# A change to a kernel

A Trainium2 kernel in Tile for eight cores. Each change is traced through the code before it is run; then its result is given, and at the end why.

## The inputs

From the reference program:

~~~python
D_MODEL = 1024
BATCH = 1
SEQ = 512
DEPTH = 1
CHUNK = 64
N_HEADS = 8
HEAD_DIM = 64
D_ATTN = N_HEADS * HEAD_DIM
LEFT_CHUNKS = 8
BAND = (LEFT_CHUNKS + 1) * CHUNK
REL_CLIP = 128
N_REL = 2 * REL_CLIP + 1
D_CONV = D_MODEL // 2
CONV_W = 31
N_BRANCH = 2
D_IN = 2 * D_CONV + 3 * D_ATTN + N_BRANCH * D_MODEL
PEER_HEADS = 8
PEER_NKEYS = 128
PEER_N = PEER_NKEYS * PEER_NKEYS
PEER_DQ = 256
PEER_DH = PEER_DQ // 2
PEER_TOPK = 16
PEER_BLOCK = 128
EPS = 1e-6
NEG_INF = -1e30
kernel_name = 'hybrid_conv_chunkattn_peer_adaln'
_drawn_inputs = setup_float32
def setup_float32(seed: int = 0) -> dict:
    key = jax.random.key(0)
    ks = jax.random.split(key, 24)
    f32 = jnp.float32
    def nrm(k, shape, scale):
        return jax.random.normal(k, shape, f32) * scale
    L, D = DEPTH, D_MODEL
    return {
        'x': nrm(ks[0], (BATCH, SEQ, D), 1.0),
        'c': nrm(ks[1], (BATCH, D), 1.0),
        'w_ada': nrm(ks[2], (L, D, 6 * D), 0.5 * D ** -0.5),
        'b_ada': nrm(ks[3], (L, 6 * D), 0.02),
        'norm1_g': 1.0 + nrm(ks[4], (L, D), 0.1),
        'norm2_g': 1.0 + nrm(ks[5], (L, D), 0.1),
        'w_in': nrm(ks[6], (L, D, D_IN), D ** -0.5),
        'conv_dw': nrm(ks[7], (L, CONV_W, D_CONV), CONV_W ** -0.5),
        'conv_b': nrm(ks[8], (L, D_CONV), 0.02),
        'conv_ln_g': 1.0 + nrm(ks[9], (L, D_CONV), 0.1),
        'conv_ln_b': nrm(ks[10], (L, D_CONV), 0.02),
        'w_conv_out': nrm(ks[11], (L, D_CONV, D), D_CONV ** -0.5),
        'q_norm_g': 1.0 + nrm(ks[12], (L, HEAD_DIM), 0.1),
        'k_norm_g': 1.0 + nrm(ks[13], (L, HEAD_DIM), 0.1),
        'rel_bias': nrm(ks[14], (L, N_HEADS, N_REL), 0.5),
        'w_attn_out': nrm(ks[15], (L, D_ATTN, D), D_ATTN ** -0.5),
        'w_out': nrm(ks[16], (L, D, D), D ** -0.5),
        'peer_wq': nrm(ks[17], (L, D, PEER_HEADS * PEER_DQ), D ** -0.5),
        'peer_keys': nrm(ks[18], (L, PEER_HEADS, 2, PEER_NKEYS, PEER_DH), PEER_DH ** -0.5),
        'peer_u': nrm(ks[19], (L, PEER_N, D), D ** -0.5),
        'peer_v': nrm(ks[20], (L, PEER_N, D), PEER_HEADS ** -0.5),
    }
def setup_float32(seed=0):
    import zlib
    import numpy as np
    out = dict(_drawn_inputs(seed))
    spreads = {}
    factors = {'b_ada': 4.096,
     'norm1_g': 4.14,
     'norm2_g': 2.697,
     'conv_b': 8.0,
     'conv_ln_g': 4.216,
     'conv_ln_b': 23.077,
     'q_norm_g': 8.0,
     'k_norm_g': 8.0,
     'rel_bias': 4.995}
    for name, (base, spread) in spreads.items():
        noise = np.random.default_rng([zlib.crc32(name.encode()), seed]).standard_normal(out[name].shape)
        drawn = base * np.exp(spread * noise) if base else spread * noise
        out[name] = __import__('jax').numpy.asarray(drawn.astype(out[name].dtype))
    for name, factor in factors.items():
        out[name] = (out[name] * factor).astype(out[name].dtype)
    return out
def setup_inputs():
    return {k: jnp.asarray(v).astype(jnp.bfloat16) for k, v in setup_float32(0).items()}
~~~

## The kernel

This version passes the check below. Parts that the changes do not touch are left out, as marked.

~~~python
from concourse import mybir
import concourse.bass as bass
from concourse.masks import make_identity
BF = mybir.dt.bfloat16
F32 = mybir.dt.float32
U32 = mybir.dt.uint32
ALU = mybir.AluOpType
AF = mybir.ActivationFunctionType
AX = mybir.AxisListType
EN = mybir.EngineType
GROUPS = [list(range(8))]
EPS = 1e-6
# ... lines 13 to 19 left out
def kernel(tc, ins, outs):
    nc = tc.nc
    V, S, T, P, Q = nc.vector, nc.scalar, nc.tensor, nc.gpsimd, nc.sync
    def exchange(dst, src, **kw):
        red = "reduce" in kw
        with tc.collective(replica_groups=GROUPS, shared_outs=[dst], shared_ins=[src] if red else [], sems=1) as cc:
            (r,) = cc.sems
            inc = cc.remote_dma_broadcast_einops(dst, src, remote_sem=r, **kw)
            cc.wait_inc(r, inc, acquire=[dst], acquire_for_writing=[src] if red else [])
    def exchanges(*parts):
        with tc.collective(replica_groups=GROUPS, shared_outs=[p[0] for p in parts], sems=len(parts)) as cc:
            incs = []
            for (dst, src, kw), r in zip(parts, cc.sems):
                incs.append((r, cc.remote_dma_broadcast_einops(dst, src, remote_sem=r, **kw), dst))
            for r, inc, dst in incs:
                cc.wait_inc(r, inc, acquire=[dst])
    x, w_in = ins["x"], ins["w_in"]
    with tc.sbuf_pool(name="const", bufs=1) as cst, tc.sbuf_pool(name="big", bufs=1) as big, \
            tc.psum_pool(name="ps", bufs=8) as psp, tc.tile_pool(name="dr", bufs=1, space=bass.MemoryType.DRAM) as drp, \
            tc.manual_schedule(engines={EN.PE, EN.Activation, EN.DVE, EN.SP, EN.Pool}):
        def bank(dt=F32):
            return psp.tile([128, 512] if dt == F32 else [128, 1024], dt, tag="b", name="b")
        wa = big.tile([128, 16384], BF, tag="r1", name="xa")
        xt = wa[:, 6144:10240].rearrange("p (t n) -> p t n", t=4)
        wab = wa[:, 10240:12288].rearrange("p (b n) -> p b n", b=8)
        wqkv = wa[:, 12288:13824].rearrange("p (b n) -> p b n", b=8)
        wgt = wa[:, 13824:15872].rearrange("p (b n) -> p b n", b=8)
        wad = [wa[:, 0:2048].rearrange("p (b n) -> p b n", b=8), wa[:, 2048:6144].rearrange("p (b n) -> p b n", b=8)]
        ust = big.tile([128, 16, 1024], BF, tag="r2", name="ust")
        wy = big.tile([128, 16, 1024], BF, tag="wv", name="wy")
        wco, wao, wot = wy[:, 0:4, :], wy[:, 4:8, :], wy[:, 8:16, :]
        wqh = cst.tile([128, 8, 256], BF, name="wqh")
        keyT = cst.tile([128, 2, 128], BF, name="keyT")
        fr = tc.sbuf_pool(name="front", bufs=1)
# ... lines 54 to 59 stand in the diff
        S.activation(out=dmy[:], in_=epst[:], func=AF.Tanh)
        brows = frp.tile([72, 128], BF, name="brows")
        rows_of = lambda n: ins[n][0, :].rearrange("(b p) -> b p", p=128)
        S.dma_start(out=brows[0:48, :], in_=rows_of("b_ada"))
        S.dma_start(out=brows[48:56, :], in_=rows_of("norm1_g"))
        ident = cst.tile([128, 128], BF, name="ident")
        make_identity(nc, ident[:])
        rb = frp.tile([1, 257], BF, name="rb")
        cw = frp.tile([16, 2, 64], BF, name="cw")
        P.memset(cw[:], 0.0)
        def load_x(t):
            Q.dma_start(out=xt[:, t, :], in_=x[0, 128 * t:128 * t + 128, :])
        def load_ada(h):
            w = 256 + 256 * h
# ... lines 74 to 84 stand in the diff
            Q.dma_start(out=dst, in_=w_in[0, :, bass.ds(pid * n + base, n)].rearrange("(b p) n -> p b n", p=128))
        for j in range(2):
            wcol(wqkv[:, :, 64 * j:64 * j + 64], 1024 + 512 * j, 64)
        qkg = frp.tile([128, 2, 64], BF, name="qkg")
        for j, n in enumerate(("q_norm_g", "k_norm_g")):
            P.dma_start(out=qkg[:, j, :], in_=ins[n][0:1, :].to_broadcast([128, 64]))
        P.dma_start(out=brows[56:64, :], in_=rows_of("norm2_g"))
        P.dma_start(out=brows[64:68, :], in_=rows_of("conv_ln_g"))
        P.dma_start(out=brows[68:72, :], in_=rows_of("conv_ln_b"))
        cbrow = frp.tile([1, 64], BF, name="cbrow")
        xo = frp.tile([64, 1024], BF, name="xo")
# ... lines 96 to 104 stand in the diff
            Q.dma_start(out=mb[:], in_=bass.AP(fap.tensor, fap.offset, [[1, 128], [1, 512]]))
            load_ada(1)
            Q.dma_start(out=cbrow[:], in_=ins["conv_b"][0:1, bass.ds(pid * 64, 64)])
            load_u(0)
            Q.dma_start(out=wao, in_=ins["w_attn_out"][0].rearrange("(b p) n -> p b n", p=128))
            Q.dma_start(out=wco, in_=ins["w_conv_out"][0].rearrange("(b p) n -> p b n", p=128))
# ... lines 111 to 117 stand in the diff
        def loads_b():
            load_u(2)
            Q.dma_start(out=wqh[:], in_=ins["peer_wq"][0, :, bass.ds(pid * 256, 256)].rearrange("(b p) n -> p b n", p=128))
            Q.dma_start(out=kst[:], in_=ins["peer_keys"][0, bass.ds(pid, 1)].rearrange("h z k d -> k (h z) d"))
            load_u(3)
        identf = cst.tile([128, 128], F32, name="identf")
        V.tensor_copy(out=identf[:], in_=ident[:])
        flip = cst.tile([128, 128], BF, name="flip")
        P.memset(flip[:], 0.0)
        P.affine_select(out=flip[:], in_=flip[:], compare_op=ALU.not_equal, fill=1.0, base=-127,
                        pattern=[[1, 128]], channel_multiplier=1)
        onesf = cst.tile([128, 128], F32, name="onesf")
        V.memset(onesf[:], 1.0)
        onesb = cst.tile([128, 128], BF, name="onesb")
        V.memset(onesb[:], 1.0)
        meanb = cst.tile([128, 128], BF, name="meanb")
        V.memset(meanb[:], 1.0 / 1024)
        mhalf = cst.tile([128, 1], F32, name="mhalf")
        V.memset(mhalf[:], -0.5)
        cf = frp.tile([128, 3, 8], F32, name="cf")
        chl = frp.tile([128, 8, 2], BF, name="chl")
        S.activation(out=cf[:, 0, :], in_=ccol[:], func=AF.Tanh, scale=0.5)
        S.activation(out=dmy[:], in_=epst[:], func=AF.Sqrt)
        V.scalar_tensor_tensor(out=cf[:, 1, :], in0=cf[:, 0, :], scalar=1.0, in1=ccol[:], op0=ALU.add, op1=ALU.mult)
        V.tensor_scalar(out=cf[:, 2, :], in0=cf[:, 1, :], scalar1=0.5, scalar2=None, op0=ALU.mult)
        V.tensor_copy(out=chl[:, :, 0], in_=cf[:, 2, :])
        V.tensor_tensor(out=chl[:, :, 1], in0=cf[:, 2, :], in1=chl[:, :, 0], op=ALU.subtract)
        fdr = drp.tile([1, 640], BF, name="fdr")
        mb = frp.tile([128, 512], BF, name="mb")
        frow = frp.tile([1, 640], BF, name="frow")
        def bias_row():
            V.tensor_copy(out=frow[:, 0:384], in_=rb[:, 256:257].to_broadcast([1, 384]))
            pc, pf = bank(BF), bank()
            rc = frp.tile([128, 2], BF, name="rc")
            for k in range(2):
                T.transpose(pc[:, 2 * k:2 * k + 1], rb[:, 128 - 128 * k:256 - 128 * k], ident[0:1, 0:1])
            V.tensor_copy(out=rc[:], in_=pc[:, 0:4].rearrange("p (a b) -> p a b", b=2)[:, :, 0])
            for k in range(2):
                T.matmul(pf[0:1, 128 * k:128 * k + 128], lhsT=rc[:, k:k + 1], rhs=flip[:], start=True, stop=True)
            V.tensor_copy(out=frow[:, 384:640], in_=pf[0:1, 0:256])
        f1 = tc.sbuf_pool(name="f1", bufs=1)
        f1p = f1.__enter__()
        ss = frp.tile([128, 4], F32, name="ss")
        rs = frp.tile([128, 3, 4], F32, name="rs")
        rh = frp.tile([128, 4], BF, name="rh")
# ... lines 163 to 169 stand in the diff
                    S.activation(out=junk[:], in_=xt[:, t, :], func=AF.Square, accum_out=ss[:, t:t + 1])
            r = slice(t0, t1)
            S.activation(out=rs[:, 0, r], in_=ss[:, r], func=AF.Sqrt, scale=1.0 / 1024, bias=epst[:])
            V.reciprocal(out=rs[:, 0, r], in_=rs[:, 0, r])
# ... lines 174 to 179 stand in the diff
        def modcols(h):
            n = 2 + 2 * h
            pm = bank()
            for k in range(n):
                for b in range(8):
                    T.matmul(pm[:, 2 * k:2 * k + 2], lhsT=wad[h][:, b, 128 * k:128 * k + 128], rhs=chl[:, b, :], start=b == 0, stop=b == 7)
            mc = frp.tile([128, n], F32, name="mc%d" % h)
            V.tensor_reduce(out=mc[:], in_=pm[:, 0:2 * n].rearrange("p (k z) -> p k z", z=2), axis=AX.X, op=ALU.add)
            return mc
        xrs = []
        def scaled(b, r):
            if b == len(xrs):
                xrs.append(bank())
# ... lines 193 to 217 stand in the diff
        mod = cst.tile([128, 48], F32, name="mod")
# ... lines 219 to 224 stand in the diff
            copier = [V.tensor_copy, V.tensor_copy, P.tensor_copy, S.copy, V.tensor_copy, P.tensor_copy, S.copy, V.tensor_copy]
            def wide(b):
                h32 = hp.tile([128, 512], F32, name="h32")
                S.activation(out=h32[:], in_=xrs[b][:], func=AF.Identity, scale=a1[:, b:b + 1], bias=mod[:, b:b + 1])
                h32s.append(h32)
            def low(b):
                for t in range(4):
                    T.matmul(pq[t][:, 0:128], lhsT=hls[b][:, 128 * t:128 * t + 128], rhs=wqkv[:, b, 0:128], start=False, stop=b == 7)
            hls = []
            for b in range(4):
                wide(b)
            pq = [bank() for _ in range(4)]
            copier[0](out=hh[:, 0, :], in_=h32s[0][:])
            for b in range(8):
                if b < 7:
                    copier[b + 1](out=hh[:, b + 1, :], in_=h32s[b + 1][:])
                hl = hp.tile([128, 512], BF, name="hl")
                hls.append(hl)
                V.tensor_tensor(out=hl[:], in0=h32s[b][:], in1=hh[:, b, :], op=ALU.subtract)
                for t in range(4):
                    T.matmul(pq[t][:, 0:192], lhsT=hh[:, b, 128 * t:128 * t + 128], rhs=wqkv[:, b, :], start=b == 0, stop=False)
# ... lines 246 to 251 left out
        qk = frp.tile([128, 4, 128], F32, name="qk")
        vv = frp.tile([128, 4, 64], BF, name="vv")
        ssq = frp.tile([128, 8], F32, name="ssq")
# ... lines 255 to 263 left out
        P.tensor_tensor(out=dtap[:], in0=id2[:].unsqueeze(1).to_broadcast([128, 16, 64]),
                        in1=wtap[:].unsqueeze(2).to_broadcast([128, 16, 64]), op=ALU.mult)
        iom = cst.tile([128, 128, 16], BF, name="iom")
        a2 = cst.tile([128, 8], F32, name="a2")
        ga1 = cst.tile([128, 8], F32, name="ga1")
        f2 = tc.sbuf_pool(name="f2", bufs=1, reuse_waits="tile")
        f2p = f2.__enter__()
        pab = [bank() for _ in range(2)]
        for j in (1, 0):
            for b in range(8):
                T.matmul(pab[j][:], lhsT=wab[:, b, 128 * j:128 * j + 128], rhs=hh[:, b, :], start=b == 0, stop=b == 7)
        qk8 = qk[:].rearrange("p t (a d) -> p (t a) d", a=2)
        V.tensor_tensor(out=sq[:, 4:8, :], in0=qk8[:, 4:8, :], in1=qk8[:, 4:8, :], op=ALU.mult)
        V.tensor_reduce(out=ssq[:, 4:8], in_=sq[:, 4:8, :], axis=AX.X, op=ALU.add)
        rq = f2p.tile([128, 4, 2], F32, name="rq")
        S.activation(out=rq[:].rearrange("p t a -> p (t a)"), in_=ssq[:], func=AF.Sqrt, scale=1.0 / 64, bias=epst[:])
        gq = f2p.tile([128, 64], F32, name="gq")
        V.scalar_tensor_tensor(out=gq[:], in0=qkg[:, 0, :], scalar=0.125, in1=qkg[:, 1, :], op0=ALU.mult, op1=ALU.mult)
        V.reciprocal(out=rq[:], in_=rq[:])
        u2 = frp.tile([128, 544], BF, name="u2")
        P.memset(u2[:], 0.0)
        tb = f1p.tile([128, 512], F32, tag="dg", name="tb")
        tb1 = f2p.tile([64, 512], F32, name="tb1")
        ta = f2p.tile([64, 512], F32, name="ta")
        S.activation(out=tb[:], in_=pab[1][:], func=AF.Tanh, scale=0.5)
        S.activation(out=tb1[:], in_=tb[0:64, :], func=AF.Identity, bias=onesf[0:64, 0:1])
        S.copy(out=ta[:], in_=pab[0][0:64, :])
        for t in range(4):
            S.copy(out=vv[:, t, :], in_=pq[t][:, 128:192])
        qn = f2p.tile([128, 2, 4, 64], F32, name="qn")
        hl5 = f2p.tile([128, 4, 5, 64], BF, name="hl5")
        qk4 = qk[:].rearrange("p t (a d) -> p t a d", a=2)
        P.tensor_tensor(out=qn[:, 0], in0=qk4[:, :, 0, :], in1=rq[:, :, 0:1].to_broadcast([128, 4, 64]), op=ALU.mult)
        P.tensor_copy(out=hl5[:, :, 0, :], in_=qn[:, 0])
        P.tensor_tensor(out=hl5[:, :, 1, :], in0=qn[:, 0], in1=hl5[:, :, 0, :], op=ALU.subtract)
        V.tensor_tensor(out=qn[:, 1], in0=qk4[:, :, 1, :], in1=gq[:].unsqueeze(1).to_broadcast([128, 4, 64]), op=ALU.mult)
        V.tensor_tensor(out=qn[:, 1], in0=qn[:, 1], in1=rq[:, :, 1:2].to_broadcast([128, 4, 64]), op=ALU.mult)
        V.tensor_copy(out=hl5[:, :, 2, :], in_=qn[:, 1])
        V.tensor_copy(out=hl5[:, :, 3, :], in_=hl5[:, :, 2, :])
        V.tensor_tensor(out=hl5[:, :, 4, :], in0=qn[:, 1], in1=hl5[:, :, 2, :], op=ALU.subtract)
        V.scalar_tensor_tensor(out=u2[64:128, 29:541], in0=tb[64:128, :], scalar=1.0, in1=pab[0][64:128, :], op0=ALU.add, op1=ALU.mult)
        gs = frp.tile([128, 2, 512], BF, name="gs")
        def gate(j):
            pg = bank()
            for b in range(8):
                T.matmul(pg[:], lhsT=wgt[:, b, 128 * j:128 * j + 128], rhs=hh[:, b, :], start=b == 0, stop=b == 7)
            S.activation(out=gs[:, j, :].rearrange("p (s t k) -> p s t k", s=8, t=4),
                         in_=pg[:].rearrange("p (t s k) -> p s t k", t=4, s=8), func=AF.Tanh, scale=0.5)
        gate(0)
        mc2 = modcols(1)
        modx2 = cst.tile([128, 8, 4], F32, name="modx2")
        P.tensor_tensor(out=u2[0:64, 30:542], in0=tb1[:], in1=ta[:], op=ALU.mult)
        qkT = f2p.tile([128, 3, 512], BF, name="qkT")
        for j in (1, 2, 0):
            w = 64 if j == 2 else 128
            pt = bank(BF)
            for t in range(4):
                T.transpose(pt[0:w, 128 * t:128 * t + 128], hl5[:, t, 2 * j:2 * j + w // 64, :].rearrange("p a d -> p (a d)"), ident[:])
# ... lines 322 to 334 stand in the diff
        pr = wa[:, 0:2048].rearrange("p (t n) -> p t n", t=4)
        st = f2p.tile([128, 4, 3], F32, name="st")
        pcv = bank()
        def conv(t):
            for p in range(16):
                T.matmul(pcv[:, 64 * t:64 * t + 64], lhsT=u2[:, 128 * t + 2 * p:128 * t + 2 * p + 128], rhs=dtap[:, p, :], start=p == 0, stop=False)
            T.matmul(pcv[:, 64 * t:64 * t + 64], lhsT=onesb[0:1, :], rhs=cbrow[:], start=False, stop=True)
        conv(0)
        def score(t):
            n = 128 * t + 128
            psc = bank()
            T.matmul(psc[:, 0:n], lhsT=qkT[:, 0, 128 * t:n], rhs=qkT[:, 1, 0:n], start=True, stop=False)
            T.matmul(psc[:, 0:n], lhsT=qkT[0:64, 0, 128 * t:n], rhs=qkT[0:64, 2, 0:n], start=False, stop=False)
            T.matmul(psc[:, 0:n], lhsT=flip[:], rhs=mb[:, 512 - n:512], start=False, stop=True)
            V.tensor_reduce(out=st[:, t, 0:1], in_=psc[:, 0:n], axis=AX.X, op=ALU.max, negate=True)
            S.activation(out=pr[:, t, 0:n], in_=psc[:, 0:n], func=AF.Exp, bias=st[:, t, 0:1], accum_out=st[:, t, 1:2])
        pT = wa[:, 6144:8192].rearrange("p (t k n) -> p t k n", t=4, k=4)
        def turn(t):
            pt = bank(BF)
            for k in range(t + 1):
                T.transpose(pt[:, 128 * k:128 * k + 128], pr[:, t, 128 * k:128 * k + 128], ident[:])
            V.tensor_copy(out=pT[:, t, 0:t + 1, :], in_=pt[:, 0:128 * t + 128].rearrange("p (k q) -> p k q", q=128))
        for t in range(4):
            score(t)
        conv(1)
        conv(2)
        turn(0)
        turn(1)
        conv(3)
        S.copy(out=send[:, 1], in_=pcv[:, 0:256].rearrange("p (t c) -> p t c", t=4))
        turn(2)
        turn(3)
        po = bank()
        for t in range(4):
            for k in range(t + 1):
                T.matmul(po[:, 64 * t:64 * t + 64], lhsT=pT[:, t, k, :], rhs=vv[:, k, :], start=k == 0, stop=k == t)
# ... lines 371 to 386 stand in the diff
        V.bn_stats(out=bns[:], in_=rc_)
# ... lines 388 to 423 stand in the diff
        V.tensor_tensor(out=vz[:], in0=pz[:, 0:256].rearrange("p (j l) -> p j l", j=4), in1=lnb(0), op=ALU.mult)
        V.tensor_tensor(out=vz[:], in0=vz[:], in1=lnb(1), op=ALU.add)
# ... lines 426 to 433 stand in the diff
        m1 = f2p.tile([128, 8, 64], F32, name="m1")
        m2 = f2p.tile([128, 8, 64], F32, name="m2")
        mg = f2p.tile([128, 8, 64], BF, name="mg")
        v8 = lambda t: t[:, 0:512].rearrange("p (d l) -> p d l", d=8)
# ... lines 438 to 444 stand in the diff
                T.matmul(pw[d // 4][:, 64 * (d % 4):64 * (d % 4) + 64], lhsT=wot[:, j, 128 * d:128 * d + 128], rhs=mg[:, j, :], start=j == 0, stop=j == 7)
        x1T = cst.tile([128, 8, 64], F32, name="x1T")
        bch = lambda t, n: t[:, 4 * n:4 * n + 4].unsqueeze(2).to_broadcast([128, 4, 64])
        s1 = f2p.tile([128, 8, 64], BF, name="s1")
        for n in range(2):
            h = slice(4 * n, 4 * n + 4)
# ... lines 451 to 457 stand in the diff
        for n in range(2):
            V.tensor_tensor(out=m2[:, 4 * n:4 * n + 4], in0=x1T[:, 4 * n:4 * n + 4], in1=bch(a2, n), op=ALU.mult)
        x1p = f2p.tile([128, 8, 4, 32], F32, name="x1p")
        P.memset(x1p[:], 0.0)
# ... lines 462 to 467 stand in the diff
        for n in range(2):
            h = slice(4 * n, 4 * n + 4)
            V.tensor_tensor(out=m1[:, h], in0=m2[:, h], in1=r2[:].unsqueeze(1).to_broadcast([128, 4, 64]), op=ALU.mult)
            V.tensor_tensor(out=h2[:, h], in0=m1[:, h], in1=mod[:, 24 + 4 * n:28 + 4 * n].unsqueeze(2).to_broadcast([128, 4, 64]), op=ALU.add)
# ... lines 472 to 484 stand in the diff
            for j in range(4):
                T.transpose(px[:, 128 * j:128 * j + 128], x1p[:, 4 * n + j].rearrange("p t k -> p (t k)"), identf[:])
            S.copy(out=x1k[:, 512 * n:512 * n + 512], in_=px[:])
        S.activation(out=dmy[:], in_=epst[:], func=AF.Gelu)
        f2.__exit__(None, None, None)
        fr.__exit__(None, None, None)
        with tc.sbuf_pool(name="ex", bufs=1, reuse_waits="tile") as ex, tc.sbuf_pool(name="lp", bufs=1, reuse_waits="tile") as lp:
            vt = big.tile([128, 16, 1024], BF, tag="wv", name="vt")
            P.tensor_copy(out=vt[0:1, 0, 0:1], in_=h2a[0:1, 0, 0, 0, 0:1])
            for i in range(0, 16, 4):
                Q.dma_start(out=vt[:, i:i + 4, :],
                            in_=ins["peer_v"][0, 128 * i:128 * i + 512, :].rearrange("(i j) d -> j i d", j=128))
            h2t = [h2a[:, b // 4, :, b % 4, :].rearrange("p r (t k) -> p t r k", t=4) for b in range(8)]
            qT = ex.tile([128, 2, 512], BF, name="qT")
            for z in range(2):
                pqq = bank()
                for b in range(8):
                    T.matmul(pqq[:], lhsT=wqh[:, b, 128 * z:128 * z + 128], rhs=h2t[b], start=b == 0, stop=b == 7)
                (S.copy if z else V.tensor_copy)(out=qT[:, z, :], in_=pqq[:])
            psc = []
            for g in range(2):
                ps = bank()
                for t in (2 * g, 2 * g + 1):
                    for z in range(2):
                        c = 256 * (t % 2) + 128 * z
                        T.matmul(ps[:, c:c + 128], lhsT=qT[:, z, 128 * t:128 * t + 128], rhs=keyT[:, z, :], start=True, stop=True)
                psc.append(ps)
# ... lines 512 to 515 left out
            def act(i):
                pa = bank()
                for b in range(8):
                    T.matmul(pa[:], lhsT=ut[:, b, i, :], rhs=h2t[b], start=b == 0, stop=b == 7)
                S.activation(out=A[:, i, :], in_=pa[:], func=AF.Gelu)
# ... lines 521 to 524 left out
            for a0, na, nb in rows:
                for q in range(na):
                    P.memset(stm[:, a0 + q, :], float(pos + nb * q))
                    P.memset(dsm[:, a0 + q, :], float(pos + nb * q - last))
                    last = pos + nb * q
                pos += na * nb
            def route(tiles, mid):
                nt = len(tiles)
                m = 2 * nt
                sv = lp.tile([128, m, 16], F32, name="sv")
                si = lp.tile([128, m, 16], U32, name="si")
                ws_ = [lp.tile([128, 128], F32, name="wk%d" % j, bufs=1) for j in range(m)]
# ... lines 537 to 548 left out
                cand = lp.tile([128, nt, 50], F32, name="cand")
                pos = 0
                for a0, na, nb in rows:
                    n = na * nb
                    V.tensor_tensor(out=cand[:, :, pos:pos + n].rearrange("p h (a b) -> p h a b", b=nb),
                                    in0=sv4[:, :, 0, a0:a0 + na].unsqueeze(3).to_broadcast([128, nt, na, nb]),
# ... lines 555 to 620 left out
            def onehots(t, lt, c):
                oi, oj = oh[:, t % 2, 0], oh[:, t % 2, 1]
                mid = lambda q: lt[:, q, 16 * c:16 * c + 16].unsqueeze(1).to_broadcast([128, 128, 16])
                V.tensor_tensor(out=oj, in0=iom[:], in1=mid(1), op=ALU.is_equal)
                V.tensor_tensor(out=oi, in0=iom[:], in1=mid(0), op=ALU.is_equal)
                V.tensor_tensor(out=oi, in0=oi, in1=mid(2), op=ALU.mult)
            def spread(t):
                oi, oj = oh[:, t % 2, 0], oh[:, t % 2, 1]
                for g in range(4):
                    pw = bank()
                    for q in range(4):
                        k = 4 * g + q
                        T.matmul(pw[:, 128 * q:128 * q + 128], lhsT=oj[:, :, k], rhs=oi[:, :, k], start=True, stop=True)
                    S.copy(out=xw[:, 0, t, :, :, 4 * g:4 * g + 4], in_=pw[:].rearrange("p (t c i) -> p c i t", t=4, c=8))
                f = lambda a: a.rearrange("p r i l -> p r (i l)")
                exchange(f(xw[:, 1, t]), f(xw[:, 0, t]), rearrange="R p S f -> S p R f")
            def gated(t):
                av = A[:, :, 128 * t:128 * t + 128].rearrange("p i (r k) -> p i r k", r=8)
                V.tensor_tensor(out=av, in0=av, in1=xw[:, 1, t].rearrange("p r i k -> p i r k"), op=ALU.mult)
            red = ex.tile([128, 1024], BF, name="red")
            fib = ex.tile([128, 1024], BF, name="fib")
            own = lambda a, t: a[32 * t:32 * t + 16, :]
            def down(t, n):
                acc = bank()
                for i in range(16):
                    T.matmul(acc[:], lhsT=A[:, i, 128 * t:128 * t + 128], rhs=vt[:, i, 512 * n:512 * n + 512], start=i == 0, stop=i == 15)
                return acc
            def reduced(t, accs, cols):
                part = lp.tile([128, 1024], BF, name="part", bufs=2)
                for c, acc in zip(cols, accs):
                    V.tensor_tensor(out=part[:, c:c + 512], in0=acc[:], in1=ga2[:, c:c + 512], op=ALU.mult)
                c = slice(cols[0], cols[-1] + 512)
                exchange(own(red, t)[:, c], part[:, c], reduce="R (S k) d -> S k d", op=ALU.add)
            def final(t, c0=0, c1=1024):
                c = slice(c0, c1)
                V.tensor_tensor(out=own(fib, t)[:, c], in0=own(red, t)[:, c], in1=own(x1k, t)[:, c], op=ALU.add)
                ev = every[32 * t:32 * t + 16, :, c]
                exchange(ev, own(fib, t)[:, c], repeat="R p f -> S p R f")
                Q.dma_start(out=outs[0][0, 128 * t:128 * t + 128, c].rearrange("(r k) d -> k r d", r=8), in_=ev)
            nxt = iter(range(16))
            acts = lambda n: [act(next(nxt)) for _ in range(n)]
# ... lines 662 to 665 left out
            every = big.tile([128, 8, 1024], BF, tag="ut", name="every")
# ... lines 667 to 674 left out
            onehots(2, lt, 2)
            spread(2)
            a01 = down(0, 1)
            gated(1)
            onehots(3, lt, 3)
            a10 = down(1, 0)
            reduced(0, [a00, a01], [0, 512])
            spread(3)
            a11 = down(1, 1)
            gated(2)
            final(0)
            a20 = down(2, 0)
            reduced(1, [a10, a11], [0, 512])
            a21 = down(2, 1)
            gated(3)
            final(1)
# ... lines 691 to 698 stand in the diff
~~~

## The check

Each version is built for the chip and then run in the instruction-level simulator with its race detector on. The run must end, and the outputs must be finite and agree with the reference within bounds. A version can fail by a data race, a semaphore race, a deadlock, NaN or inf, wrong values, a read of memory that it has not written, or a refusal by the build. The simulator fills memory that was never written with NaN and refuses most reads of bytes that still belong to an earlier tile. Tile gives a tile its slot at its first write; tiles of one tag take their slots in the order in which the code first writes them, while other ready work may be reordered; a deadlock over slots is found when the kernel is built. The race detector takes semaphore waits and drains, with what follows from them, as order. Queue order serves between TensorE's matmuls and transposes, except in the row-tile case below; on another engine it does not order a compute instruction's write after an earlier compute instruction's read, whatever the distance. It also counts as data races, when nothing orders them, two engines on one PSUM bank and 32-partition quadrant, reads included; two matmuls from different row tiles of one tiling mode into one bank and quadrant; and two Pool instructions in which different Q7 cores both read or both write the same 16 partitions, the cores being counted from each operand's start partition. A wait on an engine's compute instruction covers its earlier compute instructions. Most reads of SBUF or PSUM bytes last written under another tensor's name are refused, padding included.

## Change 1, to the kernel above

~~~diff
--- before.py
+++ after.py
@@ -54,6 +54,7 @@
         frp = fr.__enter__()
         ccol = frp.tile([128, 8], BF, name="ccol")
         S.dma_start(out=ccol[:], in_=ins["c"][0, :].rearrange("(p b) -> p b", b=8))
+        S.dma_start(out=xt[:, 2, :], in_=x[0, 256:384, :])
         epst = cst.tile([128, 1], F32, name="epst")
         V.memset(epst[:], EPS)
         dmy = cst.tile([128, 1], F32, name="dmy")
@@ -74,11 +75,10 @@
             Q.dma_start(out=wad[h], in_=ins["w_ada"][0, :, bass.ds(pid * w + 2048 * h, w)].rearrange("(p b) n -> p b n", b=8))
         load_x(0)
         load_x(1)
-        load_x(2)
         pid = nc.sync.partition_id()
-        Q.dma_start(out=rb[:], in_=ins["rel_bias"][0, bass.ds(pid, 1), :])
         load_ada(0)
         load_x(3)
+        Q.dma_start(out=rb[:], in_=ins["rel_bias"][0, bass.ds(pid, 1), :])
         Q.dma_start(out=cw[0:15, :, :], in_=ins["conv_dw"][0, 0:30, bass.ds(pid * 64, 64)].rearrange("(a b) c -> a b c", b=2))
         Q.dma_start(out=cw[15:16, 0, :], in_=ins["conv_dw"][0, 30:31, bass.ds(pid * 64, 64)])
         def wcol(dst, base, n):
@@ -96,9 +96,9 @@
         kst = frp.tile([128, 2, 128], BF, name="kst")
         def loads_a():
             wcol(wqkv[:, :, 128:192], 2048, 64)
-            Q.dma_start(out=fdr[:], in_=frow[:])
             for j in range(4):
                 wcol(wab[:, :, 64 * j:64 * j + 64], 512 * (j // 2), 64)
+            Q.dma_start(out=fdr[:], in_=frow[:])
             for j in range(2):
                 wcol(wgt[:, :, 128 * j:128 * j + 128], 2560 + 1024 * j, 128)
             fap = fdr[:]
@@ -111,7 +111,6 @@
             for t in range(4):
                 Q.dma_start(out=xo[16 * t:16 * t + 16, :], in_=x[0, bass.ds(pid * 16 + 128 * t, 16), :])
             Q.dma_start(out=wot, in_=ins["w_out"][0].rearrange("(b p) n -> p b n", p=128))
-            load_u(1)
         def load_u(g):
             Q.dma_start(out=ust[:, 4 * g:4 * g + 4, :],
                         in_=ins["peer_u"][0, 512 * g:512 * g + 512, :].rearrange("(i j) d -> j i d", j=128))
@@ -163,7 +162,6 @@
         junk = f1p.tile([128, 1024], BF, tag="rsb", name="junk")
         dg = f1p.tile([128, 4, 2, 128], BF, tag="dg", name="dg")
         V.scalar_tensor_tensor(out=wa[:, 2048:3072], in0=xt[:, 1, :], scalar=1.0, in1=xt[:, 1, :], op0=ALU.mult, op1=ALU.mult, accum_out=ss[:, 1:2])
-        bias_row()
         def rms(t0, t1):
             for t in range(t0, t1):
                 if t != 1:
@@ -174,6 +172,7 @@
             V.tensor_copy(out=rh[:, r], in_=rs[:, 0, r])
             V.tensor_copy(out=rs[:, 1, r], in_=rh[:, r])
             V.tensor_tensor(out=rs[:, 2, r], in0=rs[:, 0, r], in1=rs[:, 1, r], op=ALU.subtract)
+        def diag(t0, t1):
             for t in range(t0, t1):
                 for z in range(2):
                     V.tensor_scalar(out=dg[:, t, z, :], in0=ident[:], scalar1=rs[:, 1 + z, t:t + 1], scalar2=None, op0=ALU.mult)
@@ -193,25 +192,25 @@
             for t in r:
                 for z in range(2):
                     T.matmul(xrs[b][:, 128 * t:128 * t + 128], lhsT=xt[:, t, 128 * b:128 * b + 128], rhs=dg[:, t, z, :], start=z == 0, stop=z == 1)
+        pt = bank(BF)
+        T.transpose(pt[:, 0:72], brows[:], ident[0:72, 0:72])
+        bc = cst.tile([128, 72], F32, name="bc")
+        V.tensor_copy(out=bc[:], in_=pt[:, 0:72])
         rms(0, 3)
+        diag(0, 1)
         mc = modcols(0)
         modx = cst.tile([128, 8, 2], F32, name="modx")
         exchange(modx[:], mc[:], repeat="R p f -> S p R f")
         V.tensor_copy(out=wqkv[0:1, 0, 128:129], in_=mc[0:1, 0:1])
-        loads_a()
+        diag(1, 3)
         for b in range(4):
             scaled(b, range(3))
         rms(3, 4)
-        pt = bank(BF)
-        T.transpose(pt[:, 0:72], brows[:], ident[0:72, 0:72])
-        bc = cst.tile([128, 72], F32, name="bc")
-        V.tensor_copy(out=bc[:], in_=pt[:, 0:72])
+        diag(3, 4)
+        bias_row()
+        loads_a()
         for b in range(4):
             scaled(b, range(3, 4))
-        pt = bank(BF)
-        T.transpose(pt[:, 0:16], cw[:].rearrange("a b c -> a (b c)"), ident[0:16, 0:16])
-        wtap = frp.tile([128, 16], F32, name="wtap")
-        V.tensor_scalar(out=wtap[:], in0=pt[:, 0:16], scalar1=0.5, scalar2=None, op0=ALU.mult)
         id2 = frp.tile([128, 64], BF, name="id2")
         P.tensor_tensor(out=id2[:], in0=ident[:, 0:64], in1=ident[:, 64:128], op=ALU.add)
         dtap = frp.tile([128, 16, 64], BF, name="dtap")
@@ -219,6 +218,10 @@
         V.tensor_tensor(out=mod[:, 0:16], in0=modx[:].rearrange("p r f -> p (r f)"), in1=bc[:, 0:16], op=ALU.add)
         a1 = cst.tile([128, 8], F32, name="a1")
         V.scalar_tensor_tensor(out=a1[:], in0=mod[:, 8:16], scalar=1.0, in1=bc[:, 48:56], op0=ALU.add, op1=ALU.mult)
+        pt = bank(BF)
+        T.transpose(pt[:, 0:16], cw[:].rearrange("a b c -> a (b c)"), ident[0:16, 0:16])
+        wtap = frp.tile([128, 16], F32, name="wtap")
+        V.tensor_scalar(out=wtap[:], in0=pt[:, 0:16], scalar1=0.5, scalar2=None, op0=ALU.mult)
         hh = f1p.tile([128, 8, 512], BF, name="hh")
         with tc.sbuf_pool(name="hp", bufs=5) as hp:
             h32s = []
@@ -322,13 +325,15 @@
             (S.copy if j == 2 else V.tensor_copy)(out=qkT[0:w, j, :], in_=pt[0:w, 0:512])
         ut = big.tile([128, 8, 16, 128], BF, tag="ut", name="ut")
         ublk = iter(range(16))
-        def utr(*engines):
-            for e in engines:
-                i = next(ublk)
-                pu = bank(BF)
-                for b in range(8):
-                    T.transpose(pu[:, 128 * b:128 * b + 128], ust[:, i, 128 * b:128 * b + 128], ident[:])
-                (V.tensor_copy if e == "v" else S.copy)(out=ut[:, :, i, :], in_=pu[:].rearrange("p (b e) -> p b e", b=8))
+        def turned():
+            i = next(ublk)
+            pu = bank(BF)
+            for b in range(8):
+                T.transpose(pu[:, 128 * b:128 * b + 128], ust[:, i, 128 * b:128 * b + 128], ident[:])
+            return i, pu
+        def settle(p, e):
+            i, pu = p
+            (V.tensor_copy if e == "v" else S.copy)(out=ut[:, :, i, :], in_=pu[:].rearrange("p (b e) -> p b e", b=8))
         gr = frp.tile([128, 8, 2, 64], BF, name="gr")
         send = frp.tile([128, 2, 4, 64], BF, name="send")
         recv = frp.tile([64, 2, 8, 64], BF, name="recv")
@@ -371,16 +376,20 @@
         V.reciprocal(out=st[:, :, 2], in_=st[:, :, 1])
         V.tensor_tensor(out=send[:, 0], in0=po[:, 0:256].rearrange("p (t c) -> p t c", t=4),
                         in1=st[:, :, 2:3].to_broadcast([128, 4, 64]), op=ALU.mult)
-        a2a = {"rearrange": "R (S k) t c -> S (t k) R c"}
-        exchanges((modx2[:], mc2[:], {"repeat": "R p f -> S p R f"}), (recv[:, 1], send[:, 1], a2a), (recv[:, 0], send[:, 0], a2a))
         gate(1)
+        both = tc.collective(replica_groups=GROUPS, shared_outs=[modx2[:], recv[:, 1], recv[:, 0], gr[:]], sems=4)
+        cc = both.__enter__()
+        a2a = "R (S k) t c -> S (t k) R c"
+        incs = [cc.remote_dma_broadcast_einops(modx2[:], mc2[:], remote_sem=cc.sems[0], repeat="R p f -> S p R f")]
+        for z in (1, 0):
+            incs.append(cc.remote_dma_broadcast_einops(recv[:, z], send[:, z], remote_sem=cc.sems[2 - z], rearrange=a2a))
+        P.tensor_copy(out=ust[0:1, 4, 0:1], in_=send[0:1, 0, 0, 0:1])
+        load_u(1)
+        cc.wait_inc(cc.sems[1], incs[1], acquire=[recv[:, 1]])
         f2.__exit__(None, None, None)
         f1.__exit__(None, None, None)
         f2 = tc.sbuf_pool(name="f3", bufs=1, reuse_waits="tile")
         f2p = f2.__enter__()
-        V.tensor_tensor(out=mod[:, 16:48], in0=modx2[:].rearrange("p r f -> p (r f)"), in1=bc[:, 16:48], op=ALU.add)
-        V.scalar_tensor_tensor(out=a2[:], in0=mod[:, 32:40], scalar=1.0, in1=bc[:, 56:64], op0=ALU.add, op1=ALU.mult)
-        V.tensor_scalar(out=ga1[:], in0=mod[:, 16:24], scalar1=0.5, scalar2=None, op0=ALU.mult)
         bns = f2p.tile([64, 6], F32, name="bns")
         mv = f2p.tile([64, 4], F32, name="mv")
         rc_, ra_ = recv[:, 1].rearrange("p r c -> p (r c)"), recv[:, 0].rearrange("p r c -> p (r c)")
@@ -388,36 +397,31 @@
         V.bn_aggr(out=mv[:, 0:2], in_=bns[:])
         P.tensor_scalar(out=mv[:, 2:3], in0=mv[:, 1:2], scalar1=EPS, scalar2=None, op0=ALU.add)
         P.tensor_tensor(out=mv[:, 3:4], in0=mv[:, 2:3], in1=mhalf[0:64, :], op=ALU.pow)
-        exchange(gr[:], gs[:], rearrange="R p g (S l) -> S p R g l")
-        V.tensor_copy(out=ust[0:1, 8, 0:1], in_=gs[0:1, 1, 0:1])
+        cc.wait_inc(cc.sems[0], incs[0], acquire=[modx2[:]])
+        cc.wait_inc(cc.sems[2], incs[2], acquire=[recv[:, 0]])
+        inc = cc.remote_dma_broadcast_einops(gr[:], gs[:], remote_sem=cc.sems[3], rearrange="R p g (S l) -> S p R g l")
+        P.tensor_copy(out=ust[0:1, 8, 0:1], in_=gs[0:1, 1, 0:1])
         loads_b()
+        cc.wait_inc(cc.sems[3], inc, acquire=[gr[:]])
+        both.__exit__(None, None, None)
+        zc = f2p.tile([64, 512], BF, name="zc")
         pa = bank(BF)
         for j in range(4):
             T.transpose(pa[:, 64 * j:64 * j + 64], ra_[:, 128 * j:128 * j + 128], ident[0:64, 0:64])
         aT = f2p.tile([128, 4, 64], BF, name="aT")
-        V.tensor_copy(out=aT[:], in_=pa[:, 0:256].rearrange("p (j l) -> p j l", j=4))
-        ga2 = cst.tile([128, 1024], F32, name="ga2")
-        for n in range(2):
-            pg = bank()
-            for j in range(4):
-                dga = f2p.tile([128, 128], F32, name="dga%d" % j)
-                V.tensor_scalar(out=dga[:], in0=identf[:], scalar1=mod[:, 40 + 4 * n + j:41 + 4 * n + j], scalar2=None, op0=ALU.mult)
-                T.matmul(pg[:, 128 * j:128 * j + 128], lhsT=onesf[:], rhs=dga[:], start=True, stop=True)
-            S.copy(out=ga2[:, 512 * n:512 * n + 512], in_=pg[:])
-        xoT = cst.tile([128, 8, 64], F32, name="xoT")
-        pt = bank(BF)
-        for b in range(8):
-            T.transpose(pt[:, 64 * b:64 * b + 64], xo[:, 128 * b:128 * b + 128], ident[0:64, 0:64])
-        S.copy(out=xoT[:], in_=pt[:, 0:512].rearrange("p (b l) -> p b l", b=8))
+        S.copy(out=aT[:], in_=pa[:, 0:256].rearrange("p (j l) -> p j l", j=4))
+        V.tensor_scalar(out=zc[:], in0=rc_, scalar1=mv[:, 0:1], scalar2=mv[:, 3:4], op0=ALU.subtract, op1=ALU.mult)
         pya, pyc = bank(), bank()
         for d in range(8):
             for j in range(4):
                 T.matmul(pya[:, 64 * d:64 * d + 64], lhsT=wao[:, j, 128 * d:128 * d + 128], rhs=aT[:, j, :], start=j == 0, stop=j == 3)
-        zc = f2p.tile([64, 512], BF, name="zc")
-        V.tensor_scalar(out=zc[:], in0=rc_, scalar1=mv[:, 0:1], scalar2=mv[:, 3:4], op0=ALU.subtract, op1=ALU.mult)
         pz = bank(BF)
         for j in range(4):
             T.transpose(pz[:, 64 * j:64 * j + 64], zc[:, 128 * j:128 * j + 128], ident[0:64, 0:64])
+        pt = bank(BF)
+        for b in range(8):
+            T.transpose(pt[:, 64 * b:64 * b + 64], xo[:, 128 * b:128 * b + 128], ident[0:64, 0:64])
+        pus = [turned() for _ in range(2)]
         lnb = lambda z: bc[:, 64 + 4 * z:68 + 4 * z].unsqueeze(2).to_broadcast([128, 4, 64])
         tz = f2p.tile([128, 4, 64], F32, name="tz")
         vz = f2p.tile([128, 4, 64], F32, name="vz")
@@ -426,8 +430,6 @@
         S.activation(out=tz[:], in_=vz[:], func=AF.Tanh, scale=0.5)
         yT = f2p.tile([128, 4, 64], BF, name="yT")
         V.scalar_tensor_tensor(out=yT[:], in0=tz[:], scalar=1.0, in1=vz[:], op0=ALU.add, op1=ALU.mult)
-        S.activation(out=dmy[:], in_=epst[:], func=AF.Sqrt)
-        utr("s")
         for d in range(8):
             for j in range(4):
                 T.matmul(pyc[:, 64 * d:64 * d + 64], lhsT=wco[:, j, 128 * d:128 * d + 128], rhs=yT[:, j, :], start=j == 0, stop=j == 3)
@@ -438,7 +440,24 @@
         V.scalar_tensor_tensor(out=m2[:], in0=gr[:, :, 1, :], scalar=1.0, in1=v8(pya), op0=ALU.add, op1=ALU.mult)
         V.scalar_tensor_tensor(out=m1[:], in0=gr[:, :, 0, :], scalar=1.0, in1=v8(pyc), op0=ALU.add, op1=ALU.mult)
         V.scalar_tensor_tensor(out=mg[:], in0=m1[:], scalar=0.5, in1=m2[:], op0=ALU.mult, op1=ALU.add)
-        utr("s", "s")
+        settle(pus.pop(0), "s")
+        S.activation(out=dmy[:], in_=epst[:], func=AF.Sqrt)
+        xoT = cst.tile([128, 8, 64], F32, name="xoT")
+        S.copy(out=xoT[:], in_=pt[:, 0:512].rearrange("p (b l) -> p b l", b=8))
+        settle(pus.pop(0), "s")
+        pus = [turned() for _ in range(2)]
+        settle(pus.pop(0), "s")
+        V.tensor_tensor(out=mod[:, 16:48], in0=modx2[:].rearrange("p r f -> p (r f)"), in1=bc[:, 16:48], op=ALU.add)
+        V.scalar_tensor_tensor(out=a2[:], in0=mod[:, 32:40], scalar=1.0, in1=bc[:, 56:64], op0=ALU.add, op1=ALU.mult)
+        V.tensor_scalar(out=ga1[:], in0=mod[:, 16:24], scalar1=0.5, scalar2=None, op0=ALU.mult)
+        gah = f2p.tile([128, 8], BF, name="gah")
+        gal = f2p.tile([128, 8], F32, name="gal")
+        V.tensor_copy(out=gah[:], in_=mod[:, 40:48])
+        V.tensor_tensor(out=gal[:], in0=mod[:, 40:48], in1=gah[:], op=ALU.subtract)
+        dga = f2p.tile([128, 2, 8, 128], BF, name="dga")
+        for z, g in enumerate((gah, gal)):
+            P.tensor_tensor(out=dga[:, z], in0=ident[:].unsqueeze(1).to_broadcast([128, 8, 128]),
+                            in1=g[:].unsqueeze(2).to_broadcast([128, 8, 128]), op=ALU.mult)
         pw = [bank(), bank()]
         for d in range(8):
             for j in range(8):
@@ -451,7 +470,7 @@
             V.tensor_tensor(out=m1[:, h], in0=pw[n][:, 0:256].rearrange("p (d l) -> p d l", d=4), in1=bch(ga1, n), op=ALU.mult)
             V.tensor_tensor(out=x1T[:, h], in0=m1[:, h], in1=xoT[:, h], op=ALU.add)
             S.activation(out=s1[:, h], in_=x1T[:, h], func=AF.Square)
-        utr("s", "s")
+        pus += [turned() for _ in range(2)]
         pss = bank()
         for d in range(8):
             T.matmul(pss[:, 0:64], lhsT=meanb[:], rhs=s1[:, d, :], start=d == 0, stop=d == 7)
@@ -462,6 +481,8 @@
         P.tensor_copy(out=x1p[:, :, :, 0:16], in_=x1T[:].rearrange("p d (t k) -> p d t k", t=4))
         r2 = f2p.tile([128, 64], F32, name="r2")
         S.activation(out=r2[:], in_=pss[:, 0:64], func=AF.Sqrt, bias=epst[:])
+        while pus:
+            settle(pus.pop(0), "s")
         V.reciprocal(out=r2[:], in_=r2[:])
         h2 = cst.tile([128, 8, 64], BF, name="h2")
         h2a = cst.tile([128, 2, 8, 4, 64], BF, name="h2a")
@@ -472,13 +493,24 @@
         exchanges(*[(h2a[:, n].rearrange("p r b l -> p r (b l)"), h2[:, 4 * n:4 * n + 4].rearrange("p b l -> p (b l)"),
                      {"repeat": "R p f -> S p R f"}) for n in range(2)])
         P.iota(iom[:], pattern=[[1, 128], [0, 16]], base=0, channel_multiplier=0, allow_small_or_imprecise_dtypes=True)
+        ga2 = cst.tile([128, 1024], F32, name="ga2")
+        for n in range(2):
+            pg = bank()
+            for z in range(2):
+                T.matmul(pg[:], lhsT=onesb[:], rhs=dga[:, z, 4 * n:4 * n + 4, :].rearrange("p a b -> p (a b)"), start=z == 0, stop=z == 1)
+            S.copy(out=ga2[:, 512 * n:512 * n + 512], in_=pg[:])
         pk = bank(BF)
         for j in range(2):
             T.transpose(pk[:, 128 * j:128 * j + 128], kst[:, j, :], ident[:])
         V.tensor_copy(out=keyT[:], in_=pk[:, 0:256].rearrange("p (a b) -> p a b", a=2))
-        rest = 16 - next(ublk)
-        ublk = iter(range(16 - rest, 16))
-        utr(*("vs" * 8)[:rest])
+        for e in "vsvsvsvsvsvs":
+            i = next(ublk, None)
+            if i is None:
+                break
+            pu = bank(BF)
+            for b in range(8):
+                T.transpose(pu[:, 128 * b:128 * b + 128], ust[:, i, 128 * b:128 * b + 128], ident[:])
+            settle((i, pu), e)
         x1k = cst.tile([128, 1024], F32, name="x1k")
         for n in range(2):
             px = bank()
@@ -691,8 +723,33 @@
             b0 = down(3, 0)
             reduced(2, [a20, a21], [0, 512])
             b1 = down(3, 1)
-            final(2)
-            reduced(3, [b0], [0])
-            reduced(3, [b1], [512])
-            final(3, 0, 512)
-            final(3, 512, 1024)
+            part = lp.tile([128, 1024], BF, name="part", bufs=2)
+            halves = [slice(0, 512), slice(512, 1024)]
+            ev = [every[96:112, :, c] for c in halves]
+            rd, fb, xk = ([own(a, 3)[:, c] for c in halves] for a in (red, fib, x1k))
+            pp = [part[:, c] for c in halves]
+            scatter = lambda n, r: cc.remote_dma_broadcast_einops(rd[n], pp[n], remote_sem=r, reduce="R (S k) d -> S k d", op=ALU.add)
+            gather = lambda o, f, r: cc.remote_dma_broadcast_einops(o, f, remote_sem=r, repeat="R p f -> S p R f")
+            V.tensor_tensor(out=own(fib, 2), in0=own(red, 2), in1=own(x1k, 2), op=ALU.add)
+            V.tensor_tensor(out=pp[0], in0=b0[:], in1=ga2[:, 0:512], op=ALU.mult)
+            e2 = every[64:80, :, :]
+            with tc.collective(replica_groups=GROUPS, shared_outs=[e2, rd[0]], shared_ins=[pp[0]], sems=2) as cc:
+                ig = gather(e2, own(fib, 2), cc.sems[0])
+                ir = scatter(0, cc.sems[1])
+                cc.wait_inc(cc.sems[0], ig, acquire=[e2])
+                cc.wait_inc(cc.sems[1], ir, acquire=[rd[0]], acquire_for_writing=[pp[0]])
+            Q.dma_start(out=outs[0][0, 256:384, :].rearrange("(r k) d -> k r d", r=8), in_=e2)
+            V.tensor_tensor(out=fb[0], in0=rd[0], in1=xk[0], op=ALU.add)
+            V.tensor_tensor(out=pp[1], in0=b1[:], in1=ga2[:, 512:1024], op=ALU.mult)
+            store = lambda n: Q.dma_start(out=outs[0][0, 384:512, halves[n]].rearrange("(r k) d -> k r d", r=8), in_=ev[n])
+            with tc.collective(replica_groups=GROUPS, shared_outs=[rd[1]] + ev, shared_ins=[pp[1]], sems=3) as cc:
+                ir = scatter(1, cc.sems[0])
+                i0 = gather(ev[0], fb[0], cc.sems[1])
+                cc.wait_inc(cc.sems[0], ir, acquire=[rd[1]], acquire_for_writing=[pp[1]])
+                V.tensor_tensor(out=fb[1][:, 0:256], in0=rd[1][:, 0:256], in1=xk[1][:, 0:256], op=ALU.add)
+                P.tensor_tensor(out=fb[1][:, 256:512], in0=rd[1][:, 256:512], in1=xk[1][:, 256:512], op=ALU.add)
+                i1 = gather(ev[1], fb[1], cc.sems[2])
+                cc.wait_inc(cc.sems[1], i0, acquire=[ev[0]])
+                store(0)
+                cc.wait_inc(cc.sems[2], i1, acquire=[ev[1]])
+                store(1)
~~~

### Trace

1. Diff in order.
- Prologue: x tile 2 is loaded on the Activation queue into `xt[:, 2, :]`; `load_x(2)` leaves SP; `rb` is loaded after x tile 3.
- `loads_a`: the `fdr` store moves behind the `wab` loads, and `load_u(1)` leaves.
- `rms` splits into `rms` and `diag`; `bias_row()`, the `brows` transpose and the `cw` transpose move.
- `utr` becomes `turned`/`settle`, with PSUM banks held between them.
- Middle exchanges become one collective `both`: 4 semaphores, outputs `modx2`, `recv` twice, `gr`; `load_u(1)` goes behind a Pool marker write.
- f3: `aT` copied on Activation, `zc` earlier, `mod[:, 16:48]`, `a2`, `ga1` later, and `ga2` from bf16 `dga` hi/lo.
- Tail: `final`/`reduced` for tiles 2 and 3 become two collectives with 2 and 3 semaphores.

2. x tile 2. `S.dma_start(out=xt[:, 2, :], ...)` writes `wa` columns 8192:9216. Both `x` and `xt` are bound above. Readers are `S.activation(... in_=xt[:, t, :] ...)` and `scaled`, after it in code and tracked through the tile. SP loads 0, 1, 3, so every tile is loaded once. Closed.

3. `rb`, `bias_row`, `fdr`. On SP: rb load, then much later `wcol`, four `wab` loads, `fdr` from `frow`, `wgt`, then `mb` from `fdr`. `frow` is filled by `bias_row()`, which stands before `loads_a()` in the new text. Could SP block something `bias_row` needs? It needs `rb`, `ident`, `flip`; `rb` precedes on SP. No cycle. `frow` columns 0:384 and 384:640 are both written.

4. `diag`. `rms(0,3)` fills `rs[:, 0:3, 0:3]`. `diag(0,1)` and `diag(1,3)` write `dg` 0..2 before `scaled(b, range(3))`; `rms(3,4)` and `diag(3,4)` precede `scaled(b, range(3, 4))`. The later tile of tag "dg", `tb`, is still written after all of them. Closed.

5. Early PSUM. The `brows` bank is freed by `bc`; `pm` by `mc`. `scaled` takes 4 banks, `bias_row` two more: 6 of 8, then back to 4. The `cw` transpose makes 5, freed by `wtap`, before `wide` and `pq`. `dtap` reads `wtap` later in code. Is `wtap` behind a wait that needs `dtap`? It follows `mod[:, 0:16]` on Vector, which waits for `modx`; that exchange's source `mc` is earlier. No cycle.

6. The collective `both`. Semaphores: `modx2` gets sems[0]; z=1 gives `cc.sems[2 - 1]` = sems[1], incs[1]; z=0 gives sems[2], incs[2]. Waits: (sems[1], incs[1], `recv[:, 1]`), (sems[0], incs[0]), (sems[2], incs[2], `recv[:, 0]`), then sems[3] for `gr`. Each has one sender call and one wait, so no increment can meet another's wait.

7. Could the collective stall across cores? `gate(1)`, the source of `gs`, now stands before the entry. `mc2` and both halves of `send` are complete there too. Between wait 1 and the `gr` send Pool has `mv` work, needing `bn_stats`/`bn_aggr` on `recv[:, 1]`, already acquired. All cores run the same order and no other exchange falls between enter and exit. `gr` is not touched locally before, so offering it at the entry is safe. No wait points backward.

8. Pools inside the collective. f2 then f1 exit, f3 opens. The sends' sources `mc2`, `send`, `gs` are in `frp`, which stays until after the h2a exchange. So f3 reuses no source in flight.

9. `load_u(1)`. `P.tensor_copy(out=ust[0:1, 4, 0:1], in_=send[0:1, 0, 0, 0:1])` is a tiny bf16 copy in SBUF, legal on Pool. The load then overwrites blocks 4..7, a tracked write-after-write. The first `turned` reader of block 4 is the fifth call, after it in code. The block-8 marker likewise precedes `loads_b()`.

10. `ublk` count. 2 + 2 + 2 `turned` calls give blocks 0..5; settles are 1, 1, 1, and the while loop takes three: 6. The last loop has 12 letters for 10 blocks (6..15); at the 11th `next(ublk, None)` is None and it breaks. All 16 of `ut` are written.

11. f3 banks in order of first write: `pa` (freed by `aT`), `pya`, `pz`, `pt`, two `pu`: 5. `pz` is freed by `vz`; `pyc` comes: 5 live. After `m2`, `m1`, the settles and `xoT`, one `pu` remains of the second pair; `pw` two: 3; two more `pu`: 5; `pss`: 6. At most 6 of 8. Is `pt` rebound before `xoT` reads it? `turned` uses local `pu`, so no. Engine order: Activation does `aT`, `tz`, settle, `xoT`, settle, settle, and each input comes from earlier code. No slot deadlock.

12. Moved reads of `mod[:, 16:48]`. `ga1` is used in `bch(ga1, n)`, `a2` in `m2`, `mod[:, 24:32]` in `h2`; all stand after the new place. `modx2` is acquired by the sems[0] wait.

13. `ga2`. `gah` is bf16 of `mod[:, 40:48]`, `gal` the float32 remainder. `dga[:, z]` = ident times the broadcast column, both `[128, 8, 128]`, on Pool in SBUF. The matmul has N = 512 fp32, one bank, start at z=0 and stop at z=1, as the Trainium skill's PSUM page requires for a group. Column 128j+l of half n gives g[l] of column 40+4n+j, as before, with the remainder rounded to bf16: an error near 2^-17. `dga` lives in f3, which exits after these matmuls. `onesb` is 128 by 128.

14. Space. `dga` takes 2·8·128·2 = 4096 bytes against four tiles of 512; growth is about 2 KiB. Visible tiles come to roughly 128 KiB in `big`, 32 in `cst`, 19 in `fr`, 18 in f3, near 197 KiB of about 208 usable. Hidden lines prevent an exact total, but with f3 open the visible margin is ample.

15. Tail, first collective. `part` rotates over 2 buffers; tiles 0, 1, 2 came before, so this one follows tile 1, whose exchange ended with `acquire_for_writing`. `pp[0]` is written before entry and listed in `shared_ins`. `own(fib, 2)` reads `red` rows 64:80, acquired by `reduced(2, ...)`. `ig` uses sems[0], `ir` sems[1]; the waits match. `pp[1]` is written after and is disjoint.

16. Tail, second collective. `ir` on sems[0], `i0` sems[1], `i1` sems[2]; waits match. `fb[0]` is computed from acquired `rd[0]`. After the wait on `rd[1]`, Vector writes columns 0:256 of `fb[1]` and Pool 256:512; disjoint. Can the Pool core rule bite? All Pool operands start at partition 96 with 16 rows, and no other Pool instruction printed touches `red`, `fib` or `x1k`; the rule goes by partitions, so this leaves earlier Pool work on other tensors in these 16 partitions, likely ordered by Tile. Vector's two inputs both start at 96, one quadrant, so the Vector page's hang condition is absent. `store(0)` reads `ev[0]` after its acquire, while `i1` writes the other columns. Does the lambda `scatter` see the right `cc`? It looks up the enclosing name at call time, hence the open collective.

17. Coverage of the output: rows 256:384 whole, rows 384:512 in two halves. Complete.

18. Weighing. No fault followed from any step. The riskiest new access is the remote write of `gr` inside `both`, offered before `gs` is sent; `cc.wait_inc(cc.sems[3], inc, acquire=[gr[:]])` before `m2` reads it closes it. What remains uncertain is how the builder treats compute and pool exits inside an open collective. The forecast is a pass.

Verdict before the run: it passes the check (chance of passing: 77 in 100).

### Result

The version passed the check.

## Why change 1 passed

A near version read memory that it had not written, or went out of bounds:

~~~text
concourse.bass_interp.WorkerFailure: Worker process crashed during simulation: 1 (exit code 1), 2 (exit code 1), 3 (exit code 1), 4 (exit code 1), 5 (exit code 1), 6 (exit code 1), 7 (exit code 1), 8 (exit code 1)
Worker 1 raised RuntimeError: Attempt to read data for sbuf tensor frow_178 (id: 31) accessed memory that's uninitialized
(The other workers' errors are in this exception's `raised`, and on stderr.)
~~~

From that version to this one (the hunks that bear on the fault; 2 others are left out):

~~~diff
--- before.py
+++ after.py
@@ -203,5 +203,4 @@
         exchange(modx[:], mc[:], repeat="R p f -> S p R f")
         V.tensor_copy(out=wqkv[0:1, 0, 128:129], in_=mc[0:1, 0:1])
-        loads_a()
         diag(1, 3)
         for b in range(4):
@@ -210,4 +209,5 @@
         diag(3, 4)
         bias_row()
+        loads_a()
         for b in range(4):
             scaled(b, range(3, 4))
~~~

The place most easily broken is the SP chain through DRAM: `Q.dma_start(out=fdr[:], in_=frow[:])` inside `loads_a()` reads the row that `bias_row()` fills with its two `V.tensor_copy` writes into `frow`. A read's dependency is tracked only from a write already traced, so the store must be traced after the writes. In this version `bias_row()` stands directly before `loads_a()`, and the store waits for both copies.

The near version called `loads_a()` before `diag(1, 3)`, while `bias_row()` still came after `diag(3, 4)`. The store then had no earlier writer to wait for, and the message names it: a read of `frow_178` that is "uninitialized". The check's statement makes a read of unwritten memory a failure, and the message reports one.

The other two hunks between the versions are left out as not bearing on the fault. In the tail of this version, by the tools' source, `wait_inc` holds no engine; it makes later accesses to the `acquire` buffers wait. The adds into `fb[1]` wait on `rd[1]`, each `store` on its half of `ev`, and `scatter`, a read of the peers' `pp[n]`, is guarded by `shared_ins` and `acquire_for_writing`. By the same mechanism the `wait_inc` calls inside the open collective `both` hold no engine themselves.

On a chip. No chip run of this version is shown, and a pass in the simulator leaves that open.

The trace in hindsight. Step 3 decided it: "`bias_row()`, which stands before `loads_a()` in the new text".

Step 1 is false in "`final`/`reduced` for tiles 2 and 3 become two collectives": `reduced(2, [a20, a21], [0, 512])` stays, and only `final(2)` and the calls for tile 3 are replaced. Step 15 has this right.

Step 16's "no other Pool instruction printed touches `red`, `fib` or `x1k`" holds for Pool compute, where the add into `fb[1]` is the only one printed. It leaves aside the collective sends on `red` and `fib` in the earlier `final` and `reduced` calls.

Step 7 treats waits as points in Pool's order ("Between wait 1 and the `gr` send"); here a `wait_inc` executes nothing itself and makes later accesses to acquired buffers wait.

Step 14's total counts only visible tiles, in the phase where f3 is open; the pass settles that every phase fits. The pass settles step 18's doubt about compute and pool exits inside an open collective.

To carry over. When a load helper that also stores a computed row to DRAM is moved past the block that computes it, check that the row's writes are still traced before the store, since Tile orders a read only after writes already traced.
